# A change to a kernel

A Trainium2 kernel in raw Bass. Each change is traced through the code before it is run; then its result is given, and at the end why.

## The inputs

From the reference program:

~~~python
D_MODEL = 1024
BATCH = 1
SEQ = 256
DEPTH = 2
N_MIXERS = 2
N_HEADS = 16
HEAD_DIM = D_MODEL // N_HEADS
BLOCK_Q = 128
POOL_WINDOWS = (2, 4, 8, 16)
N_POOL_GROUPS = len(POOL_WINDOWS)
POOL_GROUP = D_MODEL // N_POOL_GROUPS
D_FF = 2816
PLE_DIM = 256
EPS = 1e-6
N_MIXERS_2 = 3
HEAD_DIM_2 = 64
N_HEADS_2 = D_MODEL // HEAD_DIM_2
D_FF_2 = 4 * D_MODEL
ROPE_THETA = 10000.0
NORM_EPS = 1e-6
NEG_INF = -1e30
NSA_KV_GROUPS = 4
NSA_CMP_LEN = 32
NSA_CMP_STRIDE = 16
NSA_CMP_HIDDEN = 4 * HEAD_DIM_2
NSA_SEL_LEN = 64
NSA_TOP_N = 16
NSA_WINDOW = 512
NSA_SEL_QBLOCK = 32
NSA_FORCE_BONUS = 1000.0
FOX_QBLOCK = 128
SWA_KV_HEADS = 2
SWA_WINDOW = 128
BAND_QBLOCK = 128
N_LAYERS_A = len(range(0, DEPTH, N_MIXERS_2))
N_LAYERS_B = len(range(1, DEPTH, N_MIXERS_2))
N_LAYERS_C = len(range(2, DEPTH, N_MIXERS_2))
_drawn_inputs = setup_inputs
def setup_inputs(seed=0):
    out = dict(first_inputs(seed))
    for name, value in second_inputs(seed + 1).items():
        if name != "x":
            out[name + "_2"] = value
    return out
def setup_inputs(seed=0):
    import zlib
    import numpy as np
    out = dict(_drawn_inputs(seed))
    spreads = {}
    factors = {'q_norm': 4.208, 'k_norm': 4.619, 'norm_ple': 5.321}
    for name, (base, spread) in spreads.items():
        noise = np.random.default_rng([zlib.crc32(name.encode()), seed]).standard_normal(out[name].shape)
        drawn = base * np.exp(spread * noise) if base else spread * noise
        out[name] = jnp.asarray(drawn.astype(out[name].dtype))
    for name, factor in factors.items():
        out[name] = (out[name] * factor).astype(out[name].dtype)
    return out
~~~

## The kernel

This version passes the check below. Parts that the changes do not touch are left out, as marked.

~~~python
from contextlib import ExitStack
import numpy as np
import concourse.bass as bass
from concourse import mybir
P = 128
TOKENS, DM = 256, 1024
TT = TOKENS // P
KC = DM // P
HEADS, DH = 16, 64
PAIRS = HEADS // 2
SLOT_HEAD = (0, 2, 1, 3)
PAIRED_HALVES = [(0, False), (2, True), (3, True), (1, False), (2, False), (0, True), (3, False), (1, True)]
GROUPS = 4
HG = HEADS // GROUPS
PLE = 256
D_FF, D_MLP = 2816, 4096
# ... lines 17 to 22 stand in the diff
HC = 2
WINDOWS = (2, 4, 8, 16)
CMP_LEN, CMP_STRIDE = 32, 16
NCMP = (TOKENS - CMP_LEN) // CMP_STRIDE + 1
NWIN = GROUPS * NCMP
WINP = 64
CPAD = 32
CMP_HID = 256
EPS = 1e-6
QSCALE = DH ** -0.5
NEG = -1e30
UNIT = 2048
RAW, RING = 3, 6
MLP_TURN, MLP_TURNS = 6, 2
FFN_U = 3 * FFN_BLOCKS
MLP_U = 2 * MLP_BLOCKS
STAGES = [
    ("ffn", FFN_U), ("stick", 16), ("ffn", FFN_U), ("ple", 5),
    ("ffn", FFN_U), ("pool", 6), ("ffn", FFN_U), ("ple", 5),
# ... lines 42 to 61 left out
ACT_AT = 10240
# ... lines 63 to 82 left out
        self.sem = ctx.enter_context(nc.semaphore(name))
# ... lines 84 to 90 left out
        return self.sem, v
class Turn:
    def __init__(self, i, each, units):
        self.i, self.each, self.units = i, each, units
def network_kernel(nc, stream, x_in, consts_in, cols_in, p_in, count_in, table_in, out):
    f32, f32r = mybir.dt.float32, mybir.dt.float32r
    ALU, ACT, AX = mybir.AluOpType, mybir.ActivationFunctionType, mybir.AxisListType
    stages = STAGES
    starts, units_total = [], 0
    norm_of, norms_total = [], 0
    for kind, n in stages:
        starts.append(units_total)
        units_total += n
        norm_of.append(norms_total)
        norms_total += 1
    ctx = ExitStack()
    with ctx:
        def sb(name, cols, dt=f32):
            return ctx.enter_context(nc.sbuf_tensor(name, [P, cols], dt))
# ... lines 110 to 129 stand in the diff
        hT_hi, hT_lo = hT_of(None)
        R = spare[:, 0:TOKENS]
        ROOTS = [spare[:, tok * P:(tok + 1) * P] for tok in range(TT)]
        ps = ctx.enter_context(nc.psum_tensor("ps", [P, 8 * 512], f32))
        def bank(b, a=0, n=512):
            return ps[:, b * 512 + a:b * 512 + a + n]
        def at(off, n):
            return arena[:, off:off + n]
        def f(ap):
            return ap.bitcast(f32)
        NST = [(at(0, 1024), at(3584, 512)), (at(ACT_AT, 1024), at(KT + 512, 512))]
        LOGS = sil[:, 0:1024], spare[:, 0:512]
        LOGW = [(at(2048, 1024), at(3072, 512)), (at(QT, 1024), at(KT, 512)),
                (at(1024, 1024), at(QT + 1024, 512)), (at(KT + 1024, 1024), at(QT + 1536, 512))]
        STICK_BANKS = {3: (1, 0), 4: (6, 7), 5: (6, 7)}
        STICK_HEADS = (6, 3, 6, 3)
        def table(name, a=0, n=None):
            o, m = NSA_TABLE[name]
            return at(TABLE + o + a, m - a if n is None else n)
        QS = [sil[:, 0:512], sil[:, 512:1024]]
        GATES_T, HIDC = at(NSA_TURNED + 768, TOKENS), at(NSA_WIN + 256, 2 * CMP_HID)
        HIDK, HIDV = at(NSA_WIN + 768, 256), at(ACT_AT, 1024)
# ... lines 152 to 166 left out
        LOGF, LOG1P = at(ACT_AT, TOKENS), at(ACT_AT + TOKENS, TOKENS)
        MINUS_C = spare[:, TOKENS:2 * TOKENS]
        FORGET, PICK = hid_hi[:, 512:512 + TOKENS], hid_hi[:, 768:768 + HEADS]
# ... lines 170 to 178 left out
        def chunk(t, c, n=1):
            return t[:, c * TOKENS:(c + n) * TOKENS]
        def pool_u(hid, h, half, tok, a, n):
            return hid[:, tok * 512 + a:tok * 512 + a + n] if half == 0 else h[:, DM + tok * 512 + a:DM + tok * 512 + a + n]
        def pooled_chunk(hid, h, g, c, n=1):
            return chunk(h, 2 * g + c, n) if g < 2 else chunk(hid, 2 * (g - 2) + c, n)
        def heads_chunk(hid, h, k, n=1):
            return chunk(hid if k < 2 else h, k, n)
        def out_bank(b):
            return bank(4 + b)
        def out_of(kind, b):
            return bank(0) if kind == "nsa" and b == 3 else out_bank(b)
        def turned_bank(c):
            return bank((4, 6, 2, 3)[c // 2], c % 2 * TOKENS, TOKENS)
        def rows_of_out(b):
            return at(b % 2 * DM + b // 2 * 512, 512)
        def lhs(t, c, tok):
            return t[:, c * TOKENS + tok * P:c * TOKENS + (tok + 1) * P]
        def unit_cols(t, u, a, n):
            s = (u % RING) * UNIT
            return t[:, s + a:s + a + n]
# ... lines 200 to 207 left out
        def S(name, free=0):
# ... lines 209 to 213 left out
        hi_done, lo_done, unit_used = S("hi_done"), S("lo_done"), S("unit_used")
        x_ready, normed, squares_ready = S("x_ready"), S("normed"), S("squares_ready")
# ... lines 216 to 219 left out
        hT_full, hT_hi_done, hT_ready = S("hT_full"), S("hT_hi_done"), S("hT_ready")
        gu_full, scaled, silu_done, second_scaled = S("gu_full"), S("scaled"), S("silu_done"), S("second_scaled")
        rows_ready, rows_turned = S("rows_ready"), S("rows_turned")
        hid_ready, hid_hi_done, hid_split = S("hid_ready"), S("hid_hi_done"), S("hid_split")
# ... lines 224 to 253 left out
        def _(sp):
            view = stream.rearrange("(n r) p c -> n r p c", r=RAW)
            def first(r):
# ... lines 257 to 280 left out
        def _(pe):
# ... lines 282 to 284 left out
            def three(dst, a_hi, a_lo, b_hi, b_lo, start, stop, begun=None):
                mm = nc.tensor.matmul(dst, a_hi, b_hi, start=start, stop=False, skip_group_check=True)
                if begun:
                    mm.then_inc(begun.sem, 1)
                nc.tensor.matmul(dst, a_hi, b_lo, start=False, stop=False, skip_group_check=True)
                return nc.tensor.matmul(dst, a_lo, b_hi, start=False, stop=stop, skip_group_check=True)
            def columns(us, fresh=False, mid={}, own=None, before={}):
                per = KC // len(us)
                b0 = 2 * (blocks_done[me] % 3)
                banks = (b0, b0 + 1) if own is None else own
# ... lines 295 to 299 left out
                for k in range(KC):
# ... lines 301 to 308 left out
                    for tok in range(TT):
                        if k == 0 and tok in before:
                            pe.wait_ge(*before[tok])
                        mm = three(bank(banks[tok]), lhs(hT_hi, k, tok), lhs(hT_lo, k, tok), unit_cols(w_hi, u, a, 512),
                                   unit_cols(w_lo, u, a, 512), k == 0, k == KC - 1)
# ... lines 314 to 317 left out
            def tile3(dst, u, a, b_hi, b_lo, start, stop):
                return three(dst, unit_cols(w_hi, u, a, P), unit_cols(w_lo, u, a, P), b_hi, b_lo, start, stop)
            def half(b0, m):
                return bank(b0 + m // 2, (m % 2) * TOKENS, TOKENS)
            def up(us, b0, tiles, full, fresh, t=None, mid={}, h=(hT_hi, hT_lo)):
                per = KC // len(us)
                for k in range(KC):
# ... lines 325 to 331 left out
                    for m in range(tiles):
                        mm = tile3(half(b0, m), u, ((k % per) * tiles + m) * P, chunk(h[0], k), chunk(h[1], k),
# ... lines 334 to 338 left out
            def project(u):
                pe.wait_ge(*hT_ready.due(me, GROUPS))
                for k in range(KC):
                    for m in range(KC):
# ... lines 343 to 345 left out
                        mm = tile3(half(4, m), v, ((k % 4) * 4 + m % 4) * P, chunk(hT_hi, k), chunk(hT_lo, k),
# ... lines 347 to 351 left out
            def project_rows(u, k, hi, lo, mid={}, banks=range(4)):
                for b in banks:
# ... lines 354 to 359 left out
                    mm = three(out_bank(b), hi[:, tok * P:(tok + 1) * P], lo[:, tok * P:(tok + 1) * P], unit_cols(w_hi, v, a, 512),
                               unit_cols(w_lo, v, a, 512), k == 0, k == KC - 1, unit_used if (k, b) == (KC - 1, 3) else None)
# ... lines 362 to 365 left out
            def turn_rows():
                for tok, copied in enumerate((copied_act, copied_dve)):
                    pe.wait_ge(*rows_copied.due(me))
                    pe.wait_ge(*copied.due(me))
                    for c in range(KC):
                        mm = nc.tensor.matmul(turned_bank(c)[:, tok * P:(tok + 1) * P], at(tok * DM + c * P, P), ROOTS[tok],
# ... lines 372 to 385 left out
                    pe.wait_ge(const_in.sem, 16)
                squares_ready.due(me, 4)
                pe.wait_ge(*squares_added.due(me))
                for tok in range(TT):
                    mm = nc.tensor.matmul(bank(7, tok * P, P), at(SQUARES + tok * P, P), K("ones").broadcast_to((P, P)), start=tok == 0, stop=True, skip_group_check=True)
                mm.then_inc(sums_full.sem, 1)
            def down(s, u, h, first, last, t=None, mid={}):
                high, rest = hid_of(s)
                unit_ready(u, t)
                pe.wait_ge(*hid_split.due(me, turn=t))
                for b in range(4):
                    if b in mid:
                        mid[b]()
                    for c in range(HC):
                        for m in (2 * b, 2 * b + 1):
                            mm = tile3(half(4, m), u, c * DM + m * P, chunk(high, h + c), chunk(rest, h + c),
                                       first and c == 0 and m % 2 == 0, last and c == HC - 1)
                    if b == 3:
# ... lines 404 to 430 stand in the diff
                            mid[k]()
                        u, a = us[k // 4], k % 4 * 512
                        if s == 0 and u < 3:
                            if k % 4 == 3:
                                unit_ready(u)
                            else:
                                pe.wait_ge(*piece_lo.due(me))
                        elif k % 4 == 0:
                            unit_ready(u, t)
# ... lines 440 to 446 stand in the diff
                        if k % 4 == 3:
                            mm.then_inc(unit_used.sem, 1)
                def turn(j, t=None):
                    pe.wait_ge(*rows_ready.due(me, turn=t))
                    for c in range(HC):
                        for tok in range(TT):
                            mm = nc.tensor.transpose(bank(2 * (j % 2), c * TOKENS + tok * P, P), at(ACT_AT + tok * 256 + c * P, P), ident)
                    mm.then_inc(rows_turned.sem, 1)
                def one(j, u, t=None, mid={}, in_down={}):
                    up_rows([u, u + 1], 2 * (j % 2), j == 0, t, mid)
                    if j:
                        down(s, u + 2, 0, j == 1, False, t, in_down)
                one(0, u0, mid={6: lambda: sums(s)} if s else {})
                rstd_ready.due(me)
                one(1, u0 + 2, mid={4: lambda: turn(0)} if s else {1: lambda: sums(s), 6: lambda: turn(0)})
                u = u0 + 5
                with pe.Fori(0, 4) as i:
                    t = Turn(i, {hid_split: 2, rows_ready: 2}, 6)
                    for b in range(2):
                        one(2 + b, u + 3 * b, t, {1: lambda: turn(1 + b, t)})
                hid_split.due(me, 2 * 3)
                rows_ready.due(me, 2 * 3)
                u += 24
                one(FFN_BLOCKS - 1, u, mid={1: lambda: turn(FFN_BLOCKS - 2)}, in_down={2: lambda: turn(FFN_BLOCKS - 1)})
                down(s, u + 3, HC, False, True)
            def mlp(s, u0):
                h = hT_of(s)
                for k in range(KC):
                    if k == 0:
                        unit_ready(u0 + 1)
                    pe.wait_ge(*hT_ready.due(me))
                    for j in range(2):
                        for m in range(2):
                            mm = tile3(half(j, m), u0 + j, (2 * k + m) * P, chunk(h[0], k), chunk(h[1], k), k == 0 and m == 0, k == KC - 1)
                        if k == KC - 1:
# ... lines 482 to 499 stand in the diff
                for tok in range(TT):
                    pe.wait_ge(*proj_free[tok].due(me))
                up(us, b0, 4, proj_full, fresh, None, mid)
            def head(off, h, a=0, n=TOKENS):
                r = DH * (h % 2)
                return arena[r:r + DH, off + (h // 2) * TOKENS + a:off + (h // 2) * TOKENS + a + n]
            def A(b0, h, a, n):
                return ps[:, b0 * 512 + h * 256 + a:b0 * 512 + h * 256 + a + n]
            def stick(s, u0):
                def transpose_half(off, b):
                    pe.wait_ge(*qn_ready.due(me))
                    for p in range(PAIRS // 2):
                        for tok in range(TT):
                            mm = nc.tensor.transpose(bank(b + p // 2, (p % 2) * TOKENS + tok * P, P), at(off + tok * 512 + p * P, P), ident)
                        if p % 2 == 1:
                            mm.then_inc(qk_full.sem, 1)
                def scores(g):
                    if g:
# ... lines 518 to 545 left out
                def weighted(g):
# ... lines 547 to 550 left out
                    for pair in range(HG // 2):
                        for tile in range(TT):
                            for j in (2 * pair, 2 * pair + 1):
                                h, s = HG * g + j, SLOT_HEAD[j]
                                r, o = DH * (h % 2), STICK_HEADS[g] * 512 + pair * TOKENS
                                v = at(QKV + 4096 + tile * DM + h * DH, DH)
# ... lines 557 to 561 left out
                def output(ks, ms):
                    for k in ks:
                        pe.wait_ge(hT_ready.sem, heads_before + k // 2 + 1)
                        for m in ms:
# ... lines 566 to 568 left out
                            mm = tile3(half(4, m), v, ((k % 4) * 4 + m % 4) * P, chunk(hT_hi, k), chunk(hT_lo, k),
# ... lines 570 to 587 left out
                transpose_half(DM, 6)
# ... lines 589 to 596 left out
                transpose_half(DM, 3)
# ... lines 598 to 615 left out
            def fox(s, u0):
                heads_before = hT_ready.seen[me] + KC
                def unit(i, mid={}):
# ... lines 619 to 628 left out
                    for k in range(KC):
                        if k in mid:
                            mid[k]()
                        for m in range(2):
                            if i % 3 < 2:
                                mm = tile3(half(b, m), u, (2 * k + m) * P, chunk(hT_hi, k), chunk(hT_lo, k), k == 0 and m == 0, k == KC - 1)
                            else:
                                mm = three(half(b, m), lhs(hT_hi, k, m), lhs(hT_lo, k, m), unit_cols(w_hi, u, k * 256, 256),
                                           unit_cols(w_lo, u, k * 256, 256), k == 0 and m == 0, k == KC - 1)
                    mm.then_inc(unit_used.sem, 1)
                def logits_and_first():
                    for k in range(KC):
# ... lines 641 to 643 left out
                        mm = tile3(half(0, 0), u0, k * P, chunk(hT_hi, k), chunk(hT_lo, k), k == 0, k == KC - 1)
                        if k == KC - 1:
                            mm.then_inc(unit_used.sem, 1)
                        for m in range(2):
                            mm = tile3(half(1, m), u0 + 1, (2 * k + m) * P, chunk(hT_hi, k), chunk(hT_lo, k), k == 0 and m == 0, k == KC - 1)
# ... lines 649 to 654 left out
                def scores(g):
# ... lines 656 to 663 left out
                    for s, first in PAIRED_HALVES:
                        h = HG * g + SLOT_HEAD[s]
                        if first:
# ... lines 667 to 683 left out
                def weighted(g):
# ... lines 685 to 691 left out
                    tA, tB = at(3072, 1024), at(ACT_AT, 512)
                    for pair in range(HG // 2):
                        for tile in range(TT):
                            for j in (2 * pair, 2 * pair + 1):
                                h, s = HG * g + j, SLOT_HEAD[j]
                                r, o = DH * (h % 2), 3 * 512 + pair * TOKENS
                                v = at(QKV + 4096 + tile * DM + h * DH, DH)
# ... lines 699 to 703 left out
                def output(u):
# ... lines 705 to 710 left out
                    def tiles(k, mid={}, banks=range(4)):
                        if k % 2 == 0:
                            pe.wait_ge(hT_ready.sem, heads_before + k // 2 + 1)
                        project_rows(u, k, heads_chunk(hid_hi, hT_hi, k), heads_chunk(hid_lo, hT_lo, k), mid, banks)
                    for k in range(4):
                        tiles(k, {0: {1: queries_taken, 2: keys_taken, 3: values_taken}, 2: {2: lambda: transposed(3)}, 3: {3: lambda: weighted(3)}}.get(k, {}))
                    for banks in ((0, 2), (1, 3)):
                        for k in range(4, KC):
                            tiles(k, banks=banks)
# ... lines 720 to 741 left out
            def nsa(s, u0):
# ... lines 743 to 749 left out
                def unit(i, b, mid={}):
                    u = u0 + i
                    unit_ready(u)
                    for k in range(KC):
                        if k in mid:
                            mid[k]()
                        for m in range(2):
                            mm = tile3(half(b, m), u, (2 * k + m) * P, chunk(hT_hi, k), chunk(hT_lo, k), k == 0 and m == 0, k == KC - 1)
                    mm.then_inc(unit_used.sem, 1)
                def values(i, b, mid={}):
                    u = u0 + i
                    unit_ready(u)
                    for k in range(KC):
                        if k in mid:
                            mid[k]()
                        for m in range(2):
                            mm = three(half(b, m), lhs(hT_hi, k, m), lhs(hT_lo, k, m), unit_cols(w_hi, u, k * 256, 256),
                                       unit_cols(w_lo, u, k * 256, 256), k == 0 and m == 0, k == KC - 1)
                    mm.then_inc(unit_used.sem, 1)
                def compress_weights(i, b, kv, mid={}):
                    pe.wait_ge(*win_ready.due(me))
                    for j in range(CMP_LEN // 2):
# ... lines 772 to 777 left out
                        mm = three(bank(b, 0, CMP_HID)[0:WINP], hid_hi[:, w:w + WINP], hid_lo[:, w:w + WINP], unit_cols(w_hi, u, a, CMP_HID),
                                   unit_cols(w_lo, u, a, CMP_HID), j == 0, j == CMP_LEN // 2 - 1)
# ... lines 780 to 861 left out
                def weighted_cmp(first, pair):
                    for thread in range(2):
                        g = first + thread
# ... lines 865 to 885 left out
                def piece(k, b):
# ... lines 887 to 892 left out
                    mm = three(out_of("nsa", b), lhs(hT_hi, k, tok), lhs(hT_lo, k, tok), unit_cols(w_hi, v, k % 4 * 512, 512), unit_cols(w_lo, v, k % 4 * 512, 512),
# ... lines 894 to 908 left out
                for k in range(KC):
# ... lines 910 to 914 left out
                    for j in range(2):
                        for m in range(2):
                            mm = tile3(half(j, m), u0 + j, (2 * k + m) * P, chunk(hT_hi, k), chunk(hT_lo, k), k == 0 and m == 0, k == KC - 1)
# ... lines 918 to 922 left out
                for k in range(KC):
                    mm = tile3(half(6, 0), u0 + 4, k * P, chunk(hT_hi, k), chunk(hT_lo, k), k == 0, k == KC - 1)
# ... lines 925 to 964 left out
                for banks in ((0, 2), (1,)):
                    for k in (5, 7):
                        for b in banks:
# ... lines 968 to 970 left out
            def pool(s, u0):
# ... lines 972 to 979 left out
                for c in range(KC):
# ... lines 981 to 983 left out
                    for tt in range(TT):
                        rhs = unit_cols(w_hi, ub, (tt * 4 + c // 2) * TOKENS, TOKENS)
                        dst = bank(c // 2, (c % 2) * TOKENS, TOKENS)
                        nc.tensor.matmul(dst, pool_u(hid_hi, hT_hi, c // 4, tt, c % 4 * P, P), rhs, start=tt == 0, stop=False, skip_group_check=True)
                        mm = nc.tensor.matmul(dst, pool_u(hid_lo, hT_lo, c // 4, tt, c % 4 * P, P), rhs, start=False, stop=tt == 1, skip_group_check=True)
# ... lines 989 to 994 left out
                for g in range(4):
                    pe.wait_ge(*hT_ready.due(me))
                    for m in (2 * g, 2 * g + 1):
                        for c in range(2):
                            mm = tile3(half(4, m), ug, (g * 2 + c) * 256 + (m % 2) * P, pooled_chunk(hid_hi, hT_hi, g, c), pooled_chunk(hid_lo, hT_lo, g, c),
                                       c == 0 and m % 2 == 0, c == 1)
                    mm.then_inc((acc_full if g < 3 else unit_used).sem, 1)
            def ple(s, u0):
# ... lines 1003 to 1007 left out
                for m in range(KC):
                    for c in range(2):
                        mm = tile3(half(4, m), u0 + 4, c * DM + m * P, chunk(hid_hi, c), chunk(hid_lo, c),
# ... lines 1011 to 1018 left out
        def _(act):
            me = "act"
            def split_to(n, t=None):
                n = min(n, units_total)
                while split[me] < n:
# ... lines 1024 to 1030 left out
                    nc.scalar.activation(unit_cols(w_hi, u, 0, UNIT), raw[:, r * UNIT:(r + 1) * UNIT], ACT.Copy).then_inc(hi_done.sem, 1)
# ... lines 1032 to 1034 left out
            def piece_high(k):
                r, a = divmod(k, 4)
                act.wait_ge((raw_in[r] if a == 3 else piece_in[k]).sem, 16)
                ins = nc.scalar.activation(unit_cols(w_hi, r, a * 512, 512), raw[:, r * UNIT + a * 512:r * UNIT + (a + 1) * 512], ACT.Copy)
# ... lines 1039 to 1043 left out
            def prepare(s):
                if s and stages[s - 1][0] == "ple":
                    act.wait_ge(unit_used.sem, starts[s] - 1)
                for b in range(4):
                    for c in (2 * b, 2 * b + 1):
# ... lines 1049 to 1053 left out
                        nc.scalar.activation(chunk(hT_of(s)[0], c), xs(c), ACT.Copy, scale=C("gains", s * KC + c, 1)).then_inc(hT_hi_done.sem, 1)
# ... lines 1055 to 1058 left out
            def norm_rows(end, ahead, kind):
                split_to(end + ahead)
                for b in (0, 2, 1, 3):
# ... lines 1062 to 1066 left out
                    if b == 2:
                        act.wait_ge(*post_rstd.due(me))
                        nc.scalar.activation(ROOTS[0], ident, ACT.Copy, scale=rstd[:, 0:1]).then_inc(copied_act.sem, 1)
                post_rstd.due(me)
            def ffn(s, u0):
                act.wait_ge(rstd_ready.sem, norm_of[s] + 1)
                def one(j, u, t=None):
                    more = t.i * t.units if t else 0
                    b0 = 2 * (j % 2)
                    last = j == FFN_BLOCKS - 1
                    ahead = u + 2 + RING
                    if last:
                        split_to(ahead - 2)
                    act.wait_ge(*gu_full.due(me, turn=t))
                    nc.scalar.activation(sil[:, 0:256], bank(b0, 0, 256), ACT.Silu, scale=rstd[:, 0:1]).then_inc(silu_done.sem, 1)
                    act.wait_ge(unit_used.sem, u + 2 + more)
                    nc.scalar.activation(sil[:, 256:512], bank(b0 + 1, 0, 256), ACT.Silu, scale=rstd[:, 1:2]).then_inc(silu_done.sem, 1)
# ... lines 1084 to 1088 left out
                    nc.scalar.activation(chunk(hid_of(s)[0], HC if last else 0, HC), bank(b0), ACT.Copy).then_inc(hid_hi_done.sem, 1)
                    if not last:
                        split_to(ahead, t)
                one(0, u0)
                one(1, u0 + 2)
                u = u0 + 5
                with act.Fori(0, 4) as i:
                    t = Turn(i, {gu_full: 2, rows_turned: 2}, 6)
                    for b in range(2):
                        one(2 + b, u + 3 * b, t)
                gu_full.due(me, 2 * 3)
                rows_turned.due(me, 2 * 3)
                split[me] += 3 * 6
                u += 24
                one(FFN_BLOCKS - 1, u)
            def mlp(s, u0):
                def one(j, used, ahead, t=None, free=None):
                    more = t.i * t.units if t else 0
                    act.wait_ge(unit_used.sem, used + more)
                    nc.scalar.activation(sil[:, 0:512], bank(j % 3), ACT.Relu).then_inc(silu_done.sem, 1)
                    split_to(ahead - 1, t)
# ... lines 1110 to 1116 stand in the diff
                one(2, u0 + 3, u0 + 8, free=u0 + 4)
                u = u0 + 4
                with act.Fori(0, MLP_TURNS) as i:
                    t = Turn(i, {hid_ready: MLP_TURN}, 2 * MLP_TURN)
                    for b in range(MLP_TURN):
                        one(3 + b, u + 2 * b + 1, u + 2 * b + 6, t, u + 2 * b + 2)
                hid_ready.due(me, MLP_TURN * (MLP_TURNS - 1))
                split[me] += 2 * MLP_TURN * (MLP_TURNS - 1)
                u += 2 * MLP_TURN * MLP_TURNS
                one(MLP_BLOCKS - 1, u + 1, u + 6, free=u + 2)
            def evacuate(dst, parts=1, own=None):
                act.wait_ge(*proj_full.due(me))
                src = bank(2 * (blocks_done[me] % 3) if own is None else own[0])
                blocks_done[me] += 1
                nc.scalar.activation(dst, src if parts == 1 else src.rearrange("p (s d) -> p s d", s=parts), ACT.Copy, scale=rstd[:, 0:1]).then_inc(proj_free[0].sem, 1)
            def transposed_high(n, b=None):
                act.wait_ge(*hT_full.due(me))
                nc.scalar.activation(chunk(hT_hi, 2 * n, 2), bank(6 + n % 2 if b is None else b), ACT.Copy).then_inc(hT_hi_done.sem, 1)
            def stick(s, u0):
                def squares(off):
                    for tok in range(TT):
                        act.wait_ge(*proj_free[tok].due(me))
                    nc.scalar.activation(at(ACT_AT, DM), at(off, DM), ACT.Square).then_inc(sq_ready.sem, 1)
                def queries(i):
                    for half in range(2):
                        act.wait_ge(*qk_full.due(me))
                        nc.scalar.activation(at(i * DM + QT + half * 512, 512), bank(6 - 3 * i + half), ACT.Copy, scale=q_gain8).then_inc(tr_act.sem, 1)
                def copy(n):
                    act.wait_ge(*z_full.due(me))
                    nc.scalar.activation(LOGW[n][0], ps[:, 3 * 512:5 * 512], ACT.Copy)
                    nc.scalar.activation(LOGW[n][1], bank(5), ACT.Copy).then_inc(z_used.sem, 1)
# ... lines 1148 to 1166 left out
                evacuate(at(DM, 512))
                queries(0)
                squares(DM)
# ... lines 1170 to 1177 left out
                evacuate(at(DM, 512), own=STICK_BANKS[3])
                queries(1)
                squares(DM)
# ... lines 1181 to 1206 left out
            def fox(s, u0):
# ... lines 1208 to 1213 left out
                nc.scalar.activation(PICK, K("pick"), ACT.Copy)
                act.wait_ge(*c_ready.due(me))
                nc.scalar.activation(FORGET, MINUS_C, ACT.Copy).then_inc(forget_hi.sem, 1)
                def values(g):
                    act.wait_ge(unit_used.sem, u0 + 4 + 3 * g)
                    for tok in range(TT):
                        ins = nc.scalar.activation(at(QKV + 4096 + tok * DM + g * 256, 256), bank(4 + (3 * g + 2) % 4, tok * 256, 256), ACT.Copy, scale=rstd[:, tok:tok + 1])
# ... lines 1221 to 1229 left out
                def copy_transposed():
                    act.wait_ge(*t_full.due(me))
                    nc.scalar.activation(at(3072, 1024), ps[:, 0:1024], ACT.Copy).then_inc(tA_done.sem, 1)
                def heads_high(g):
                    if g != 1:
                        act.wait_ge(*hT_full.due(me))
                    nc.scalar.activation(heads_chunk(hid_hi, hT_hi, 2 * g, 2), HEADS_1 if g == 1 else bank(3), ACT.Copy).then_inc(hT_hi_done.sem, 1)
                def heads_aside():
                    act.wait_ge(*hT_full.due(me))
                    nc.scalar.activation(HEADS_1, bank(3), ACT.Copy).then_inc(aside_done.sem, 1)
# ... lines 1240 to 1267 left out
            def nsa(s, u0):
                def copy_duplicates(kv):
                    for b in range(2):
# ... lines 1271 to 1273 left out
                        nc.scalar.activation(dst[0:DH], src[0:DH], ACT.Copy)
                        nc.scalar.activation(dst[DH:P, :, 0:TOKENS - 1], src[DH:P, :, 1:TOKENS], ACT.Copy).then_inc(dup_act.sem, 1)
                def windows_high(kv):
# ... lines 1277 to 1280 left out
                    nc.scalar.activation(hid_hi[:, 0:NWIN * 16], at(NSA_WIN + kv * 16 * NWIN, NWIN * 16), ACT.Copy).then_inc(win_hi.sem, 1)
                def values(branch, used, b):
                    act.wait_ge(unit_used.sem, used)
                    for tok in range(TT):
                        ins = nc.scalar.activation(at(NSA_KV + branch * 512 + tok * 256, 256), bank(b, tok * 256, 256), ACT.Copy, scale=rstd[:, tok:tok + 1])
# ... lines 1286 to 1300 left out
                def copy_turned(n):
                    thread, g, br, pair = nsa_job(n)
                    act.wait_ge(*t_full.due(me))
                    if br == "cmp":
                        nc.scalar.activation(cmp_turned(thread), bank(2 * thread, 256, 256), ACT.Copy).then_inc(tA_done.sem, 1)
                    else:
                        nc.scalar.activation(turned_of(n)[0], bank(2 * thread), ACT.Copy).then_inc(tA_done.sem, 1)
                def heads_high(q):
# ... lines 1309 to 1311 left out
                    nc.scalar.activation(pair_of_chunks(hT_hi, q), bank(7).rearrange("p (a t) -> p a t", a=2), ACT.Copy).then_inc(hT_hi_done.sem, 1)
# ... lines 1313 to 1315 left out
                def hidden_keys():
                    act.wait_ge(*zeros_ready.due(me, 2))
                    act.wait_ge(*hidT_full.due(me))
                    for fc in range(2):
                        ins = nc.scalar.activation(HIDK[:, fc * P:(fc + 1) * P].rearrange("p (g c) -> p g c", g=GROUPS)[:, :, 0:NCMP],
                                                   bank(5, fc * 64, NWIN).rearrange("p (g c) -> p g c", g=GROUPS), ACT.Copy)
                    ins.then_inc(hid_cmp.sem, 1)
                nc.scalar.activation(IDENT_M, ident, ACT.Copy)
                nc.scalar.activation(MASK_M, K("mask", P, P), ACT.Copy).then_inc(masks_ready.sem, 1)
# ... lines 1325 to 1393 left out
            def pool(s, u0):
                act.wait_ge(rstd_ready.sem, norm_of[s] + 1)
                for b in range(2):
                    b0 = 2 * (blocks_done[me] % 3)
                    blocks_done[me] += 1
                    act.wait_ge(*proj_full.due(me))
                    for tok in range(TT):
                        if b or tok:
                            act.wait_ge(unit_used.sem, u0 + 2 * b + 2)
                        nc.scalar.activation(pool_u(hid_hi, hT_hi, b, tok, 0, 512), bank(b0 + tok), ACT.Copy, scale=rstd[:, tok:tok + 1]).then_inc(u_hi_done.sem, 1)
                    if b == 0:
                        split_to(u0 + 8)
                for g in range(4):
                    act.wait_ge(*pooled.due(me))
                    nc.scalar.activation(pooled_chunk(hid_hi, hT_hi, g, 0, 2), at(2048 + g * 512, 512), ACT.Copy).then_inc(hT_hi_done.sem, 1)
# ... lines 1409 to 1419 left out
            nc.scalar.activation(q_gain8, C("q_gain"), ACT.Copy, scale=QSCALE).then_inc(proj_free[0].sem, 3)
            for s, ((kind, n), u0) in enumerate(zip(stages, starts)):
                if kind == "ple":
                    act.wait_ge(*row_in.due(me, 16))
                    act.wait_ge(unit_used.sem, u0 - 1)
                    nc.scalar.activation(chunk(hid_hi, 0, 2), at(9216, 512), ACT.Copy).then_inc(p_hi_done.sem, 1)
# ... lines 1426 to 1439 left out
        def _(dve):
            me = "dve"
            def split_to(n, t=None):
                n = min(n, units_total)
                while split[me] < n:
# ... lines 1445 to 1448 left out
                    nc.vector.tensor_tensor(unit_cols(w_lo, u, 0, UNIT), raw[:, r * UNIT:(r + 1) * UNIT], f(unit_cols(w_hi, u, 0, UNIT)),
                                            ALU.subtract).then_inc(lo_done.sem, 1)
# ... lines 1451 to 1453 left out
            def piece_low(k):
# ... lines 1455 to 1459 left out
                ins = nc.vector.tensor_tensor(unit_cols(w_lo, r, a * 512, 512), raw[:, r * UNIT + a * 512:r * UNIT + (a + 1) * 512],
                                              f(unit_cols(w_hi, r, a * 512, 512)), ALU.subtract)
# ... lines 1462 to 1466 left out
            def low(s, first, n=2):
                for c in range(first, first + n):
                    dve.wait_ge(*hT_hi_done.due(me))
                    nc.vector.scalar_tensor_tensor(chunk(hT_of(s)[1], c), xs(c), C("gains", s * KC + c, 1), f(chunk(hT_of(s)[0], c)), ALU.mult, ALU.subtract).then_inc(hT_ready.sem, 1)
# ... lines 1471 to 1476 left out
            def mean_square(b):
                dve.wait_ge(*sums_full.due(me))
                nc.vector.tensor_scalar(var, ps[:, b * 512:b * 512 + TT * P:P], 1.0 / DM, EPS, ALU.mult, ALU.add).then_inc(var_ready.sem, 1)
# ... lines 1480 to 1491 left out
            def ffn(s, u0):
                def one(j, u, t=None):
                    b0 = 2 * (j % 2)
                    last = j == FFN_BLOCKS - 1
                    ahead = u + 2 + RING
                    if last:
                        split_to(ahead - 2)
                    for tok in range(TT):
                        dve.wait_ge(*silu_done.due(me, turn=t))
                        ins = nc.vector.scalar_tensor_tensor(at(ACT_AT + tok * 256, 256), bank(b0 + tok, 256, 256), rstd[:, tok:tok + 1],
# ... lines 1502 to 1505 left out
                    dve.wait_ge(*hid_hi_done.due(me, turn=t))
                    h = HC if last else 0
                    nc.vector.tensor_tensor(chunk(hid_of(s)[1], h, HC), bank(b0), f(chunk(hid_of(s)[0], h, HC)), ALU.subtract).then_inc(hid_split.sem, 1)
                    if not last:
# ... lines 1510 to 1516 left out
                each = {silu_done: 4, hid_hi_done: 2}
                with dve.Fori(0, 4) as i:
                    t = Turn(i, each, 6)
                    for b in range(2):
                        one(2 + b, u + 3 * b, t)
                for sig, n in each.items():
                    sig.due(me, n * 3)
                split[me] += 3 * 6
                u += 24
                one(FFN_BLOCKS - 1, u)
                gu_full.due(me, FFN_BLOCKS)
                hid_split.due(me, FFN_BLOCKS)
            def mlp(s, u0):
                second = at(ACT_AT + 512, 512)
                def one(j, ahead, t=None):
                    dve.wait_ge(*silu_done.due(me, turn=t))
                    times_rstd(second, sil[:, 0:512]).then_inc(second_scaled.sem, 1)
                    dve.wait_ge(*second_scaled.due(me, turn=t))
                    if j:
                        dve.wait_ge(*hid_split.due(me, turn=t))
                    nc.vector.tensor_tensor(at(ACT_AT, 512), second, second, ALU.mult).then_inc(hid_ready.sem, 1)
# ... lines 1538 to 1544 stand in the diff
                take_rstd(7)
                one(0, u0 + 6)
                one(1, u0 + 7)
                one(2, u0 + 8)
                u = u0 + 4
                each = {silu_done: MLP_TURN, second_scaled: MLP_TURN, hid_hi_done: MLP_TURN, hid_split: MLP_TURN}
                with dve.Fori(0, MLP_TURNS) as i:
                    t = Turn(i, each, 2 * MLP_TURN)
                    for b in range(MLP_TURN):
                        one(3 + b, u + 2 * b + 6, t)
                for sig, n in each.items():
                    sig.due(me, n * (MLP_TURNS - 1))
                split[me] += 2 * MLP_TURN * (MLP_TURNS - 1)
                u += 2 * MLP_TURN * MLP_TURNS
                one(MLP_BLOCKS - 1, u + 6)
                hid_split.due(me)
            def add_to_x(s, kind, end, post):
                more = s + 1 < len(stages)
                if kind in POST:
                    split_to(end + (2 if kind == "nsa" else 3))
                    given = 4 * (s + 1 + post)
                    for tok in range(TT):
                        dve.wait_ge(squares_ready.sem, given + 2 * tok + 1)
                        nc.vector.tensor_copy(rows_of_out(tok), out_bank(tok))
                        step(nc.vector.tensor_scalar(half_var[:, tok:tok + 1], row_squares[:, tok:tok + 1], 1.0 / DM, EPS, ALU.mult, ALU.add))
                        dve.wait_ge(squares_ready.sem, given + 2 * tok + 2)
                        nc.vector.scalar_tensor_tensor(var[:, tok:tok + 1], row_squares[:, tok + 2:tok + 3], 1.0 / DM, half_var[:, tok:tok + 1],
# ... lines 1572 to 1620 left out
            def evacuate_t(dsts, done, scale=None):
                b0 = 2 * (blocks_done[me] % 3)
                blocks_done[me] += 1
                dve.wait_ge(*proj_full.due(me))
                times_rstd(dsts[0], bank(b0), scale).then_inc(proj_free[0].sem, 1)
                dve.wait_ge(unit_used.sem, done)
                times_rstd(dsts[1], bank(b0 + 1), scale).then_inc(proj_free[1].sem, 1)
            def transposed_low(g, b=None):
                dve.wait_ge(*hT_hi_done.due(me))
                nc.vector.tensor_tensor(chunk(hT_lo, 2 * g, 2), bank(6 + g % 2 if b is None else b), f(chunk(hT_hi, 2 * g, 2)), ALU.subtract).then_inc(hT_ready.sem, 1)
            def stick(s, u0):
                def keys(i, b):
                    for half in range(2):
                        dve.wait_ge(*qk_full.due(me))
                        nc.vector.tensor_scalar(at(i * DM + KT + half * 512, 512), bank(b + half), C("k_gain"), None, ALU.mult).then_inc(tr_dve.sem, 1)
                def head_sums():
                    dve.wait_ge(*sq_ready.due(me))
                    nc.vector.tensor_reduce(ssq, at(ACT_AT, DM).rearrange("p (a d) -> p a d", d=DH), AX.X, ALU.add).then_inc(ssq_ready.sem, 1)
                def normed_heads(off):
                    rows = at(off, DM).rearrange("p (a d) -> p a d", d=DH)
# ... lines 1641 to 1647 left out
                def log_sigmoid(n):
                    dve.wait_ge(*nst_raw.due(me))
                    for z, l in zip(LOGW[n], LOGS):
                        ins = nc.vector.scalar_tensor_tensor(z, z, 0.0, l, ALU.min, ALU.subtract)
# ... lines 1652 to 1661 left out
                for i, off in enumerate((0, DM, 0)):
# ... lines 1663 to 1671 left out
                evacuate(at(DM + 512, 512), u0 + 8, own=STICK_BANKS[3])
# ... lines 1673 to 1675 left out
                normed_heads(DM)
# ... lines 1677 to 1679 left out
                evacuate(at(QKV + 4096 + DM, 512), u0 + 10, own=STICK_BANKS[4])
# ... lines 1681 to 1688 left out
                evacuate(at(QKV + 4096 + DM + 512, 512), u0 + 12, own=STICK_BANKS[5])
# ... lines 1690 to 1700 left out
            def A(b0, h, a, n):
                return ps[:, b0 * 512 + h * 256 + a:b0 * 512 + h * 256 + a + n]
            def slots(ap):
                return ap.rearrange("p (pair odd) -> p odd pair", odd=2).unsqueeze(3)
            def fox(s, u0):
# ... lines 1706 to 1724 left out
                def copy_transposed():
                    dve.wait_ge(*t_full.due(me))
                    nc.vector.tensor_copy(at(ACT_AT, 512), bank(2)).then_inc(tB_done.sem, 1)
                def heads_low(g):
                    dve.wait_ge(*hT_hi_done.due(me))
                    nc.vector.tensor_tensor(heads_chunk(hid_lo, hT_lo, 2 * g, 2), HEADS_1 if g == 1 else bank(3), f(heads_chunk(hid_hi, hT_hi, 2 * g, 2)), ALU.subtract).then_inc(hT_ready.sem, 1)
# ... lines 1731 to 1738 left out
                step(nc.vector.scalar_tensor_tensor(LOGF, LOGF, 0.0, LOG1P, ALU.min, ALU.subtract))
                nc.vector.tensor_tensor_scan(MINUS_C, K("ones").broadcast_to((P, TOKENS)), LOGF, 0.0, ALU.mult, ALU.subtract).then_inc(c_ready.sem, 1)
# ... lines 1741 to 1744 left out
                nc.vector.tensor_tensor(FORGET[lower], MINUS_C[lower], f(FORGET[lower]), ALU.subtract).then_inc(forget_split.sem, 1)
# ... lines 1746 to 1778 left out
            def nsa(s, u0):
# ... lines 1780 to 1801 left out
                def low_windows(kv):
                    dve.wait_ge(*win_hi.due(me))
                    nc.vector.tensor_tensor(hid_lo[:, 0:NWIN * 16], at(NSA_WIN + kv * NWIN * 16, NWIN * 16), f(hid_hi[:, 0:NWIN * 16]), ALU.subtract).then_inc(win_ready.sem, 1)
                def maxima(n):
# ... lines 1806 to 1808 left out
                    if br == "cmp":
                        S = exps(n)[0][:, 0:256]
# ... lines 1811 to 1852 left out
                def heads_low(q):
                    dve.wait_ge(*hT_hi_done.due(me))
                    nc.vector.tensor_tensor(pair_of_chunks(hT_lo, q), bank(7).rearrange("p (a t) -> p a t", a=2), f(pair_of_chunks(hT_hi, q)), ALU.subtract).then_inc(hT_ready.sem, 1)
# ... lines 1856 to 1995 left out
            def pool(s, u0):
# ... lines 1997 to 1999 left out
                for b in range(2):
                    b0 = 2 * (blocks_done[me] % 3)
                    blocks_done[me] += 1
                    for tok in range(TT):
                        dve.wait_ge(*u_hi_done.due(me))
                        nc.vector.scalar_tensor_tensor(pool_u(hid_lo, hT_lo, b, tok, 0, 512), bank(b0 + tok), rstd[:, tok:tok + 1],
                                                       f(pool_u(hid_hi, hT_hi, b, tok, 0, 512)), ALU.mult, ALU.subtract).then_inc(proj_free[tok].sem, 1)
                    if b == 0:
                        split_to(u0 + 8)
                def pooled_low(g):
                    dve.wait_ge(*hT_hi_done.due(me))
                    nc.vector.tensor_tensor(pooled_chunk(hid_lo, hT_lo, g, 0, 2), at(2048 + g * 512, 512), f(pooled_chunk(hid_hi, hT_hi, g, 0, 2)),
                                            ALU.subtract).then_inc(hT_ready.sem, 1)
# ... lines 2013 to 2047 left out
            for s, ((kind, n), u0, nxt) in enumerate(zip(stages, starts, stages[1:] + [("", 0)])):
                split_to(u0 + (5 if kind in ("stick", "pool") else 3))
                {"ffn": ffn, "mlp": mlp, "stick": stick, "ple": ple, "pool": pool, "nsa": nsa, "fox": fox}[kind](s, u0)
                if nxt[0] == "ple":
                    dve.wait_ge(*p_hi_done.due(me))
                    row_in.due(me, 16)
                    nc.vector.tensor_tensor(chunk(hid_lo, 0, 2), at(9216, 512), f(chunk(hid_hi, 0, 2)), ALU.subtract).then_inc(p_ready.sem, 1)
# ... lines 2055 to 2211 left out
def nsa_tables():
# ... lines 2213 to 2216 left out
    first = (i % DH < 32)[:, None]
    for name, a in (("cos", np.cos(angle)), ("sin", np.where(first, -np.sin(angle), np.sin(angle))),
# ... lines 2219 to 2239 left out
def kernel(**inputs):
# ... lines 2241 to 2255 left out
    q = q.reshape(DM, 2, 2, HG, DH).transpose(0, 1, 3, 2, 4).reshape(DM, DM)
    qs = [q[:, 256 * i:256 * (i + 1)] for i in range(4)]
    head = np.array([4 * (2 * s + r) + 2 * j + t for s in range(2) for t in range(2) for j in range(2) for r in range(2)])
    gates = w[:, 2560:].reshape(DM, HEADS, 3)[:, head].reshape(DM, 3 * HEADS)
    gates = np.concatenate([gates, np.zeros((DM, P - 3 * HEADS), np.float32)], axis=1)
# ... lines 2261 to 2263 left out
    units += out_units(v["nsa_w_out_2"][0].reshape(HEADS, DH, DM)[head].reshape(DM, DM)) + mlp_units(v["mlp_w_up_2"][0], v["mlp_w_down_2"][0])
    w = v["fox_w_in_2"][0]
    logits = np.concatenate([w[:, 3072:], np.zeros((DM, 32 - HEADS), np.float32)], axis=1)
    units += as_units(chunks(np.concatenate([logits, logits, np.zeros((DM, P - 64), np.float32)], axis=1)))
    for g in range(GROUPS):
        for part in range(3):
            units += as_units(chunks(w[:, part * DM + g * 256:part * DM + (g + 1) * 256]))
# ... lines 2271 to 2287 left out
    return np.ascontiguousarray(got.reshape(4, P, 2, TOKENS).transpose(3, 0, 2, 1)).reshape(1, TOKENS, DM)
~~~

## The check

Each version is built for the chip and then run in the instruction-level simulator with its race detector on. The run must end, and the outputs must be finite and agree with the reference within bounds. A version can fail by a data race, a semaphore race, a deadlock, NaN or inf, wrong values, a read of memory that it has not written, or a refusal by the build. The simulator fills memory that was never written with NaN and refuses most reads of bytes that still belong to an earlier tile.

## Change 1, to the kernel above

~~~diff
--- before.py
+++ after.py
@@ -17,6 +17,8 @@
 FFN_BLOCKS = D_FF // 256
 MLP_BLOCKS = D_MLP // 256
 HID = 4 * 256
+HID_ROOM, H_ROOM = 40, 72
+H_EVERY_OTHER, HID_EVERY_OTHER = (0, 2, 4, 6), (9, 11)
 MOVE = 16
 HID_MOVE = {0: (16, 16), 2: (0, 4), 4: (4, 4), 6: (8, 8)}
 H_MOVE = {9: (16, 16), 11: (0, 4)}
@@ -110,20 +112,23 @@
         cols = sb("cols", NCOLS)
         stat = sb("stat", 160)
         sb("before_hid", 16)
-        hid = sb("hid", 2 * HID + P + MOVE, f32r)
+        hid = sb("hid", 2 * HID + P + HID_ROOM, f32r)
         const = sb("const", NCONST)
-        sb("before_w", 24)
         w_hi, w_lo = sb("w_hi", RING * UNIT, f32r), sb("w_lo", RING * UNIT, f32r)
-        hT = sb("hT", 2 * KC * TOKENS + MOVE, f32r)
+        hT = sb("hT", 2 * KC * TOKENS + H_ROOM, f32r)
         raw = sb("raw", RAW * UNIT)
         X = sb("X", KC * TOKENS)
         arena = sb("arena", NARENA)
         sil = sb("sil", TT * 512)
         spare = sb("spare", 512)
         def hid_of(s):
+            if s in HID_EVERY_OTHER:
+                return hid[:, 0:2 * HID:2], hid[:, 1:2 * HID:2]
             hi, lo = HID_MOVE.get(s, (0, 0))
             return hid[:, hi:HID + hi], hid[:, HID + P + lo:2 * HID + P + lo]
         def hT_of(s):
+            if s in H_EVERY_OTHER:
+                return hT[:, 0:2 * KC * TOKENS:2], hT[:, 1:2 * KC * TOKENS:2]
             hi, lo = H_MOVE.get(s, (0, 0))
             return hT[:, hi:KC * TOKENS + hi], hT[:, KC * TOKENS + lo:2 * KC * TOKENS + lo]
         hid_hi, hid_lo = hid_of(None)
@@ -404,27 +409,29 @@
                         mm.then_inc(unit_used.sem, 1)
                     elif last:
                         mm.then_inc(acc_full.sem, 1)
-            def down_tiles(u, h, banks, first=False, last=False):
+            def down_tiles(s, u, h, banks, first=False, last=False):
+                high, rest = hid_of(s)
                 for b in banks:
                     for c in range(HC):
-                        mm = three(out_bank(b), lhs(hid_hi, h + c, b % 2), lhs(hid_lo, h + c, b % 2), unit_cols(w_hi, u, c * DM + b // 2 * 512, 512),
+                        mm = three(out_bank(b), lhs(high, h + c, b % 2), lhs(rest, h + c, b % 2), unit_cols(w_hi, u, c * DM + b // 2 * 512, 512),
                                    unit_cols(w_lo, u, c * DM + b // 2 * 512, 512), first and c == 0, last and c == HC - 1)
                     if last and b < 3:
                         mm.then_inc(acc_full.sem, 1)
                     elif b == 3:
                         mm.then_inc(unit_used.sem, 1)
-            def down_rows(u, h, first, t=None):
+            def down_rows(s, u, h, first, t=None):
                 unit_ready(u, t)
                 pe.wait_ge(*hid_split.due(me, turn=t))
-                down_tiles(u, h, range(4), first)
-            def down_rows_last(u, h):
+                down_tiles(s, u, h, range(4), first)
+            def down_rows_last(s, u, h):
                 for i in range(2):
                     unit_ready(u + i)
                     pe.wait_ge(*hid_split.due(me))
-                    down_tiles(u + i, h[i], (0, 2), last=i == 1)
-                down_tiles(u, h[0], (1, 3))
-                down_tiles(u + 1, h[1], (1, 3), last=True)
+                    down_tiles(s, u + i, h[i], (0, 2), last=i == 1)
+                down_tiles(s, u, h[0], (1, 3))
+                down_tiles(s, u + 1, h[1], (1, 3), last=True)
             def ffn(s, u0):
+                h = hT_of(s)
                 def up_rows(us, b0, fresh, t, mid):
                     for k in range(KC):
                         if k in mid:
@@ -440,7 +447,7 @@
                         if fresh:
                             pe.wait_ge(*hT_ready.due(me))
                         for tok in range(TT):
-                            mm = three(bank(b0 + tok), lhs(hT_hi, k, tok), lhs(hT_lo, k, tok), unit_cols(w_hi, u, a, 512), unit_cols(w_lo, u, a, 512),
+                            mm = three(bank(b0 + tok), lhs(h[0], k, tok), lhs(h[1], k, tok), unit_cols(w_hi, u, a, 512), unit_cols(w_lo, u, a, 512),
                                        k == 0, k == KC - 1)
                             if (k, tok) == (KC - 1, 0):
                                 mm.then_inc(gu_full.sem, 1)
@@ -482,18 +489,18 @@
                             mm.then_inc(unit_used.sem, 1)
                 sums(s)
                 up([u0 + 2], 2, 2, None, False, mid={3: lambda: spread(7)}, h=h)
-                down_rows(u0 + 3, 0, True)
+                down_rows(s, u0 + 3, 0, True)
                 u = u0 + 4
                 with pe.Fori(0, MLP_TURNS) as i:
                     t = Turn(i, {hid_split: MLP_TURN}, 2 * MLP_TURN)
                     for b in range(MLP_TURN):
                         up([u + 2 * b], b % 3, 2, None, False, t, h=h)
-                        down_rows(u + 2 * b + 1, (b + 1) % 2 * HC, False, t)
+                        down_rows(s, u + 2 * b + 1, (b + 1) % 2 * HC, False, t)
                 hid_split.due(me, MLP_TURN * (MLP_TURNS - 1))
                 u += 2 * MLP_TURN * MLP_TURNS
                 up([u], 0, 2, None, False, h=h)
-                down_rows(u + 1, HC, False)
-                down_rows_last(u + 2, (0, HC))
+                down_rows(s, u + 1, HC, False)
+                down_rows_last(s, u + 2, (0, HC))
             def columns_t(us, fresh=False, mid={}):
                 b0 = 2 * (blocks_done[me] % 3)
                 blocks_done[me] += 1
@@ -1110,7 +1117,7 @@
                     act.wait_ge(*hid_ready.due(me, turn=t))
                     if free is not None:
                         act.wait_ge(unit_used.sem, free + more)
-                    nc.scalar.activation(chunk(hid_hi, j % 2 * HC, HC), at(ACT_AT, 512), ACT.Copy).then_inc(hid_hi_done.sem, 1)
+                    nc.scalar.activation(chunk(hid_of(s)[0], j % 2 * HC, HC), at(ACT_AT, 512), ACT.Copy).then_inc(hid_hi_done.sem, 1)
                     split_to(ahead, t)
                 one(0, u0 + 1, u0 + 6)
                 one(1, u0 + 2, u0 + 7)
@@ -1538,7 +1545,7 @@
                     split_to(ahead - 1, t)
                     dve.wait_ge(*hid_hi_done.due(me, turn=t))
                     h = j % 2 * HC
-                    nc.vector.tensor_tensor(chunk(hid_lo, h, HC), at(ACT_AT, 512), f(chunk(hid_hi, h, HC)), ALU.subtract).then_inc(hid_split.sem, 1)
+                    nc.vector.tensor_tensor(chunk(hid_of(s)[1], h, HC), at(ACT_AT, 512), f(chunk(hid_of(s)[0], h, HC)), ALU.subtract).then_inc(hid_split.sem, 1)
                     split_to(ahead, t)
                 split_to(u0 + 5)
                 mean_square(7)
~~~

### Trace

1. The diff, hunk by hunk.
 - Constants: `HID_ROOM, H_ROOM = 40, 72`; `H_EVERY_OTHER` holds stages 0, 2, 4, 6 and `HID_EVERY_OTHER` holds 9, 11.
 - Buffers: `hid` goes from 2192 to 2216 columns, `before_w` (24) goes, `hT` goes from 4112 to 4168. `hid_of`/`hT_of` return even and odd columns for the listed stages.
 - `down_tiles`, `down_rows`, `down_rows_last` take `s` and read `hid_of(s)`; `ffn` on PE sets `h = hT_of(s)`.
 - `up_rows`: the stationary operand reads `h[0]`, `h[1]`.
 - `mlp` on PE passes `s`; on ACT and DVE it writes `hid_of(s)`.
 - No semaphore, wait or PSUM bank is altered.

2. Space. `hid` grows by 24 columns and `before_w` gives back 24, so `w_hi` keeps its start. `hT` grows by 56 columns, 224 bytes per partition. The total cannot be formed because NCOLS, NCONST and NARENA are not printed. The interleaved views end at 2048 of 2216 and 4096 of 4168. In bounds.

3. Operand legality. `chunk(hT_of(s)[0], c)` becomes 256 elements at step 2. A later dim of an SBUF operand is an element step with a count, per the Trainium skill's SBUF page, and 2 fits easily. Element starts are 4-byte multiples, odd columns included. Partitions still come from dim 0. In `up_rows` and `down_tiles` the stepped operand is the stationary one. Step slicing already occurs in `ps[:, b * 512 : ... :P]`. `f()` bitcasts f32r to f32, the same width. The Trainium skill does not say that a stepped float32r stationary operand is refused. No failure is visible, with that small uncertainty left.

4. Same-stage names, `hT`. For stage 2, ACT writes `chunk(hT_of(s)[0], c)`, DVE's `low` writes `chunk(hT_of(s)[1], c)`, and PE reads `lhs(h[0], k, tok)`. For c=0, hi is even columns 0..510 and lo is odd columns 1..511; for c=3, 1536..2046 and 1537..2047; for c=7, 3584..4094 and 3585..4095. PE's `hT_ready.due` wait per k follows `low`. Writer and reader agree.

5. Same-stage names, `hid` in mlp. Block j=0 writes logical 0..511, physical 0..1023 (even by ACT, odd by DVE); j=1 writes 1024..2047; j=2 returns to 0..1023. PE reads `(b + 1) % 2 * HC`: the loop's first block, j=3, reads offset 2, matching `j % 2 * HC`. The last two are j=14 at 0 and j=15 at HC, matching `(0, HC)`. Before j=2 ACT waits `free=u0 + 4`, which follows block 0's down at unit u0+3. The two halves stay disjoint, and hi and lo of a half move together. This closes.

6. Stage boundaries out of an interleaved stage. In ffn the last `up_rows` precedes the last `down`, whose completion gives the sums for the next `prepare`. MATMULs complete in program order, as the Trainium skill's TensorE page states, so all reads of interleaved hT are finished before the next stage writes hT. The boundary is safe.

7. Stage boundaries into an interleaved stage. Does the old layout's last reader finish before the new writer starts? The new chunk c covers physical columns 512c..512c+511, while the plain layout has hi chunk c at 256c..256c+255 and lo at 2048 more. The two maps differ, so a block-by-block handover that was safe chunk for chunk must be tested again.

8. Stage 6 after pool (stage 5). PE ends pool with
 `for g in range(4): pe.wait_ge(*hT_ready.due(me))`, reading `pooled_chunk(hid_hi, hT_hi, g, c)`, then `mm.then_inc((acc_full if g < 3 else unit_used).sem, 1)`.
 For g=0 it reads hT hi chunks 0,1: columns 0..511, and lo 2048..2559. For g=1 it reads hi chunks 2,3: columns 512..1023, and lo 2560..3071. For g=2 and 3 it reads `hid`.
 So acc_full's first increment proves only that columns 0..511 and 2048..2559 are free.

9. The writer: `prepare(6)` runs `for b in range(4)` over chunks 2b, 2b+1 with `ACT.Copy` of `xs(c)` scaled by gains. At b=0, chunk 0 is even columns 0..510 and chunk 1 is even columns 512..1022. Formerly b=0 wrote 0..511, exactly what g=0 had released. Now chunk 1 lands on 512..1022, which PE's g=1 reads as `pooled_chunk(..., 1, 0)` and `(..., 1, 1)`. DVE's `low` adds odd columns 513..1023 in the same range.

10. Is there an order between g=1's matmuls and this write? The special wait in `prepare` is `if s and stages[s - 1][0] == "ple"`, and stage 5 is pool, so it is skipped. Lines 1049 to 1053, with the per-chunk waits, and the body of `add_to_x` for non-POST kinds are left out. The printed shape is a handover per block: acc_full once per bank for g<3, and ACT looping b over pairs of chunks. Does g=1's own `hT_ready` wait help? It orders PE behind `pooled_low(1)`; it tells ACT nothing about the end of PE's reads. The Trainium skill's overview says engines run independently unless a semaphore orders them. With x block 0 handed over after acc_full from g=0, the write to columns 512..1022 and the read by g=1 have no edge. The question stays open only through the omitted waits; the printed lines give none.

11. Stage 2 after stick, the same test. `output(ks, ms)` loops k outside and m inside; its call list is left out. Suppose the final pass holds k=7 over m=0..7, giving bank b up after m=2b+1. Bank 3's tiles then still read hi chunk 7, columns 1792..2047, when bank 1 is complete. `prepare(2)` at b=1 now writes chunk 3 at even columns 1536..2046, overlapping them; formerly chunk 3 was 768..1023. The plain layout tolerated this because chunks 6,7 were written only at b=3. This is a second suspect, weaker because the call list is unseen.

12. Stage 4 after ple. `act.wait_ge(unit_used.sem, starts[s] - 1)` covers units up to u0+3 of ple, and its remaining tiles read `hid_hi`, `hid_lo` and no hT. Safe. Stage 0 has no predecessor. Safe.

13. Into stages 9 and 11, for `hid`. Their first write of `hid` follows `up` products of x scaled by gains. Earlier `hid` readers such as fox's heads lie before that on PE. No conflict is visible.

14. Weighing. Names, bounds and values within each stage agree, so wrong values from a missed rename are unlikely, and space grows by only 224 bytes. The fault met first by strength of evidence is at pool to stage 6: ACT's chunk 1 over columns 512..1022 against PE's group 1 reads of 512..1023, an order that the old chunk-aligned layout supplied and no added wait replaces. Stick to stage 2 has the same shape and would come earlier in the run. Forecast: an unordered SBUF write after read, reported by the race detector, unless an omitted wait in `prepare` covers the whole previous stage.

Verdict before the run: it fails with a data race (chance of passing: 21 in 100).

### Result

The version failed with a data race.

~~~text
RaceCondition: Single-core race (core 0)
WRITE(hT) without proper synchronization with prior op READ(hT) which is PE instruction #1708, but this WRITE is only synchronized with PE instructions through #1696.
Prior Instruction I-1394 :  PE Matmult out=[dt.float32@ps_set+3840:[[4096, 128], [1, 256]]] in=[dt.float32r@hT_set+1792:[[4168, 128], [1, 256]], dt.float32r@w_lo_set+1920:[[12288, 128], [1, 128]]] start_tensor_calc=False stop_tensor_calc=True tile_size=(128, 128) tile_position=(0, 0)  update:S[unit_used]++1
Current Instruction I-8061 : ACT Activation wait:S[x_ready]>=12 out=[dt.float32r@hT_set+1536:[[4168, 128], [2, 256]]] in=[dt.float32@X_set+768:[[2048, 128], [1, 256]], 0, dt.float32@cols_set+19:[[427, 128], [1, 1]], 0] func=ActivationFunctionType.Copy  update:S[hT_hi_done]++1
~~~

## Trying a fix

Step 11: `cols_set+19` is stage 2's gain for chunk 3, `hT_set+1536` its even columns; PE #1708, tile k=7, m=7, still reads from 1792. ACT must wait for the stage's last unit; step 8's pool boundary needs it too, so `prepare` serves both.

~~~diff
--- before.py
+++ after.py
@@ -1052,4 +1052,6 @@
                 if s and stages[s - 1][0] == "ple":
                     act.wait_ge(unit_used.sem, starts[s] - 1)
+                elif s and s in H_EVERY_OTHER:
+                    act.wait_ge(unit_used.sem, starts[s])
                 for b in range(4):
                     for c in (2 * b, 2 * b + 1):
~~~

Instruction #1708 and pool's g=3 matmul each raise `unit_used` to `starts[s]`, after every hT read of their stage, so ACT's even columns and, through `hT_hi_done`, DVE's odd ones follow them. A deadlock would need the previous stage still to lack something held behind the new wait, such as a unit to split; that is unlikely, since ACT has by then split all of that stage's units. A fault hidden in the later stages, 9 and 11 included, is the larger remaining risk. Chance of passing: 83 in 100.

The patched version passed the check.

The run shows that the stick boundary is now ordered; the patched version was not run on a chip. The patch cures the fault but orders more than needed: in the order that steps 8 and 11 suppose, chunk 0 of stages 2 and 6 touches nothing that an unfinished tile reads, yet it now waits. In pool the last hT read is in g=1, while the wait is for g=3, so that boundary does not need the stage's last unit. At these two boundaries ACT now writes no chunk before the previous stage's last unit is used. The whole interleaving stays. That the pool boundary "needs it too" rests on left-out waits; no run tested it alone.

## Why change 1 failed

A block's `x_ready` vouches for its own output bank, and so releases only the columns whose last readers come before that bank's end. In the plain layout `prepare` on ACT wrote chunk 3 to 768 to 1023, and wrote chunk 7, on 1792 to 2047, only in the last block. The change put chunk 3 on even columns 1536 to 2046. The message shows that its write, behind `x_ready`, was ordered only through #1696, four tiles of three matmuls before #1708. That fits the end of bank 1; the lines that raise `x_ready` are left out. The Trainium skill's overview also calls unsynchronised concurrent access a real hazard, so a chip could feed PE overwritten operands.

The trace in hindsight. Step 11 decided it, on an unseen call list, which the result bears out.

Step 14 put pool to stage 6 first only "by strength of evidence"; the report is at stick to stage 2, which step 11 called "weaker" but which step 14 rightly said "would come earlier in the run". Step 5 is false in "the loop's first block, j=3, reads offset 2": that pass runs `up` for block 3, but its `down_rows` reads block 1, also at offset 2. Step 8 is false in "proves only": the `pool_u` reads of columns 1024 to 2047 and 3072 to 4095 come before g=0 on PE, so those columns are free by then too. Neither slip touches the fault.

The pool to stage 6 race of steps 8 to 10 was not run to a report; the patched version adds a wait there too. That version keeps stages 0, 4, 9 and 11 interleaved and adds no wait for them, so steps 12 and 13 hold in the simulator.

To carry over. When a buffer's column map changes, recompute for each chunk written which columns of the old layout it covers, and check that the write is ordered after the last use of all of them, by whichever engine.
